# A change to a kernel

A Trainium2 kernel in Tile. Each change is traced through the code before it is run; then its result is given, and at the end why.

## The inputs

From the reference program:

~~~python
D_MODEL = 1024
BATCH = 1
SEQ = 128
DEPTH = 1
DEC_BATCH = 1
DEC_SEQ = 2048
PAST_LEN = 128
GRID_W = 64
W_BR = 512
N_BRANCH = 3
H_A = 4
DK = 128
DV = 128
CONV_K = 3
DELTA_CHUNK = 64
G_B = 4
CH_B = W_BR // G_B
CHUNK_B = 128
G_C = 4
CH_C = W_BR // G_C
N_IN = 3 * W_BR + 4 * H_A + 6 * W_BR + N_BRANCH * D_MODEL
EPS = 1e-6
kernel_name = 'hybrid_delta_sgu_fourier_flow_step'
_drawn_inputs = setup_inputs
def setup_inputs(seed: int = 0) -> dict:
    key = jax.random.key(seed)
    ks = jax.random.split(key, 24)
    nrm = lambda k, s: jax.random.normal(k, s, jnp.float32)
    dt = jnp.exp(jax.random.uniform(ks[8], (DEPTH, 2, H_A), jnp.float32) * (np.log(0.1) - np.log(0.001)) + np.log(0.001))
    return {
        'x_prompt': nrm(ks[0], (BATCH, SEQ, D_MODEL)),
        'x_sample': nrm(ks[1], (DEC_BATCH, DEC_SEQ, D_MODEL)),
        'state_delta': 0.5 * nrm(ks[2], (DEC_BATCH, DEPTH, 2, H_A, DK, DV)),
        'c': nrm(ks[3], (DEC_BATCH, D_MODEL)),
        'c_ctx': nrm(ks[4], (D_MODEL,)),
        'ln_g': 1.0 + 0.05 * nrm(ks[5], (DEPTH, D_MODEL)),
        'w_ada': 0.5 * D_MODEL ** -0.5 * nrm(ks[6], (DEPTH, D_MODEL, 3 * D_MODEL)),
        'b_ada': 0.02 * nrm(ks[7], (DEPTH, 3 * D_MODEL)),
        'w_in': D_MODEL ** -0.5 * nrm(ks[9], (DEPTH, D_MODEL, N_IN)),
        'conv_w': CONV_K ** -0.5 * nrm(ks[10], (DEPTH, CONV_K, 3 * W_BR)),
        'a_log': jnp.log(jax.random.uniform(ks[11], (DEPTH, 2, H_A), jnp.float32, 1.0, 16.0)),
        'dt_bias': dt + jnp.log(-jnp.expm1(-dt)),
        'o_norm_g': 1.0 + 0.05 * nrm(ks[12], (DEPTH, DV)),
        'sgu_norm_g': 1.0 + 0.05 * nrm(ks[13], (DEPTH, W_BR)),
        'w_spatial': CHUNK_B ** -0.5 * nrm(ks[14], (DEPTH, G_B, CHUNK_B, CHUNK_B)),
        'b_spatial': 1.0 + 0.02 * nrm(ks[15], (DEPTH, G_B, CHUNK_B)),
        'w_branch': W_BR ** -0.5 * nrm(ks[16], (DEPTH, N_BRANCH, W_BR, D_MODEL)),
        'w_out': D_MODEL ** -0.5 * nrm(ks[17], (DEPTH, D_MODEL, D_MODEL)),
        'final_g': 1.0 + 0.05 * nrm(ks[18], (D_MODEL,)),
    }
def setup_inputs(seed=0):
    import zlib
    import numpy as np
    out = dict(_drawn_inputs(seed))
    spreads = {}
    factors = {'state_delta': 4.312, 'o_norm_g': 8.0, 'sgu_norm_g': 8.0, 'b_spatial': 8.0}
    for name, (base, spread) in spreads.items():
        noise = np.random.default_rng([zlib.crc32(name.encode()), seed]).standard_normal(out[name].shape)
        drawn = base * np.exp(spread * noise) if base else spread * noise
        out[name] = __import__('jax').numpy.asarray(drawn.astype(out[name].dtype))
    for name, factor in factors.items():
        out[name] = (out[name] * factor).astype(out[name].dtype)
    return out
~~~

## The kernel

This version passes the check below. Parts that the changes do not touch are left out, as marked.

~~~python
import math
from contextlib import ExitStack
import numpy as np
import concourse.bass as bass
import concourse.tile as tile
from concourse import mybir
from concourse._compat import with_exitstack
F32 = mybir.dt.float32
F16 = mybir.dt.float16
I32 = mybir.dt.int32
BF16 = mybir.dt.bfloat16
AF = mybir.ActivationFunctionType
ALU = mybir.AluOpType
PSUM = bass.MemoryType.PSUM
DRAM = bass.MemoryType.DRAM
AX = mybir.AxisListType
P = 128
D = 1024
KT = 8
NS = 2048
NP = 128
NTOK = NS + NP
NCH = NTOK // P
H = 4
WB = 512
EPS = 1e-6
C_QKV, C_BD, C_ZA, C_U, C_V, C_ZB, C_XC, C_ZC, C_G = 0, 1536, 1552, 2064, 2576, 3088, 3600, 4112, 4624
QUOTA = 1.6
SCAN = 1.39
MT = 0.015
XB = 4
AD = (0, 2, 4, 6)
CQ = 545
FS = 4096.0
TBS = [(0, 512), (512, 512), (1024, 512), (1536, 512), (2048, 128)]
_CONSTS = [
# ... lines 37 to 41 left out
_COFF = {}
# ... lines 43 to 46 left out
_CW = _n
_CF = _COFF["dft2"][0]
# ... lines 49 to 69 left out
    for n_, (kind, k) in enumerate(planes):
# ... lines 71 to 84 left out
    def bd(ms):
        m = np.zeros((P, P))
        for n_, x in enumerate(ms):
            m[n_ * 32:(n_ + 1) * 32, n_ * 32:(n_ + 1) * 32] = x
        return m
# ... lines 90 to 98 left out
def hybrid_flow_kernel(ctx: ExitStack, tc: tile.TileContext, x_prompt, x_sample, state_delta, c, c_ctx, ln_g, w_ada,
# ... lines 100 to 102 left out
    V, A, G, PE, SY = nc.vector, nc.scalar, nc.gpsimd, nc.tensor, nc.sync
    uid, rot = [0], [0]
    def nm(s):
        uid[0] += 1
        return f"{s}_{uid[0]}"
    def pool(stack, name, bufs, **kw):
        return stack.enter_context(tc.tile_pool(name=name, bufs=bufs, **kw))
    def sb(pl, shape, tag, dt=F32, bufs=None):
        kw = {} if bufs is None else {"bufs": bufs}
        return pl.tile(list(shape), dt, tag=tag, name=nm(tag), **kw)
    cp = pool(ctx, "cp", 1)
    xnp = pool(ctx, "xnp", 1)
    wp = pool(ctx, "wp", 2)
    drp = pool(ctx, "drp", 1, space=DRAM)
    ps_mm = pool(ctx, "ps_mm", 3, space=PSUM)
    ps_d = [pool(ctx, f"ps_d{i}", 1, space=PSUM) for i in range(3)]
    ps_chain, ps_lev, ps_out = ps_d
    ps_x = pool(ctx, "ps_x", 2, space=PSUM)
    ep = pool(ctx, "ep", 2)
    def bank(pl, shape, tag="b"):
        if pl is ps_d:
            rot[0] += 1
            pl = ps_d[rot[0] % 3]
        return pl.tile(list(shape), F32, tag=tag, name=nm(tag))
    def dram(name, shape, dt=F32):
        return drp.tile(list(shape), dt, tag=name, name=name)
# ... lines 129 to 132 left out
    K = {n_: cst[:, a:b] for n_, (a, b) in _COFF.items() if b <= _CF}
# ... lines 134 to 138 left out
    def mm(out, l, r, start=True, stop=True):
        PE.matmul(out, l, r, start=start, stop=stop)
    def mm3(out, l, r):
        mm(out, l[0], r[0], True, False)
        mm(out, l[0], r[1], False, False)
        mm(out, l[1], r[0], False, True)
    def rsqrt(out, ss, mul, w):
        V.tensor_scalar(out, ss, mul, EPS, ALU.mult, ALU.add)
        G.tensor_tensor(out, out, mhalf.to_broadcast([P, w]), ALU.pow)
    def widened(ss, pl, tag):
        sb16 = sb(pl, [P, 1], tag + "b", BF16)
        V.tensor_copy(sb16, ss)
        return sb16
    def scales(ss, pl, tag, sb16=None):
        ps = bank(ps_x, [P, 1])
        mm(ps, ones16, widened(ss, pl, tag) if sb16 is None else sb16)
        t = sb(pl, [P, 4], tag)
        V.tensor_copy(t[:, 0:1], ps)
        h = t[:, 3:4].bitcast(I32)
        V.tensor_scalar(h, t[:, 0:1].bitcast(I32), 24, None, ALU.logical_shift_right)
        V.tensor_scalar(t[:, 1:2].bitcast(I32), h, -8388608.0, 204.0 * 8388608, ALU.mult, ALU.add)
        V.tensor_scalar(t[:, 2:3].bitcast(I32), h, 8388608.0, 50.0 * 8388608, ALU.mult, ALU.add)
        return t[:, 1:2], t[:, 2:3]
    def load_w(src, nkt, cols=P, hi=None, lo=None, tag="w", bufs=5):
        return convert(read_w(src, nkt, cols, tag), nkt, cols, hi, lo, tag, bufs)
    def read_w(src, nkt, cols=P, tag="w"):
        st = sb(wp, [P, nkt, cols], "wst" if cols == P else tag + "st", bufs=2 if cols == P else 1)
        SY.dma_start(st, src.rearrange("(k p) c -> p k c", p=P))
        return st
    def converting(w, st, nkt, cols=P, hi=None, lo=None, tag="w", bufs=5):
        wpool = bwp[0] if tag == "b" else wp
        if tag == "z":
# ... lines 171 to 174 left out
        w.hi = sb(wpool, [P, nkt, cols], tag + "hi", F16, bufs=bufs) if hi is None else hi
        w.lo = sb(wpool, [P, nkt, cols], tag + "lo", F16, bufs=bufs) if lo is None else lo
        ss = sb(wp, [P, 1], "wss", bufs=4)
        A.activation(w.lo, st, AF.Square, accum_out=ss)
# ... lines 179 to 187 left out
        w.inv = sb(wp, [P, 1], "winv", bufs=10)
        V.tensor_mul(w.inv, inv, isx)
        yield
        A.activation(w.hi, st, AF.Copy, scale=s)
        V.scalar_tensor_tensor(w.lo, st, s, w.hi, ALU.mult, ALU.subtract)
    def convert(st, nkt, *args, **kw):
        w = _W()
        for _ in converting(w, st, nkt, *args, **kw):
            pass
        return w
    xh = sb(xnp, [P, KT, NTOK], "xh", F16)
    xl = sb(xnp, [P, KT, NTOK], "xl", F16)
    def gemm_T(ps, w, c0, rh, rl, nkt=KT, start=True, stop=True):
        for k in range(nkt):
            mm(ps, w.hi[:, k, c0:c0 + P], rh[:, k, :], start and k == 0, False)
            mm(ps, w.hi[:, k, c0:c0 + P], rl[:, k, :], False, False)
            mm(ps, w.lo[:, k, c0:c0 + P], rh[:, k, :], False, stop and k == nkt - 1)
            if k % 2:
                pace.part(rh.shape[-1] / 400)
    def gemm_N(ps, lh, ll, w, c0, n, nkt=KT):
        for k in range(nkt):
            mm(ps, lh[:, k, :], w.hi[:, k, c0:c0 + n], k == 0, False)
            mm(ps, lh[:, k, :], w.lo[:, k, c0:c0 + n], False, False)
            mm(ps, ll[:, k, :], w.hi[:, k, c0:c0 + n], False, k == nkt - 1)
    w_in_, w_ada_, b_ada_ = w_in[0], w_ada[0], b_ada[0]
    xs_, xp_ = x_sample[0], x_prompt[0]
    def xrows(t0, n):
        return xs_[t0:t0 + n, :] if t0 < NS else xp_[t0 - NS:t0 - NS + n, :]
    wlist = []
# ... lines 217 to 222 left out
        for db in range(KT):
# ... lines 224 to 228 left out
    def read_next():
        if len(wread) < min(len(wdone) - len(wsteps) + 2, len(wlist)):
            src, nkt, tag, bufs = wlist[len(wread)]
            wread.append(read_w(src, nkt))
    def begin():
        i = len(wdone)
        if i >= goal[0] or (wlist[i][2] == "b" and not bwp):
            return False
        if len(wread) == i:
            read_next()
        wdone.append(_W())
        wsteps.append(converting(wdone[i], wread[i], wlist[i][1], tag=wlist[i][2], bufs=wlist[i][3]))
        return True
    def weight_step():
        if wlate[0] > 0:
            wlate[0] -= 1
            if wlate[0] == 0:
                read_next()
        if wsteps or begin():
            if next(wsteps[0], 1):
                wsteps.pop(0)
                wlate[0] = 2
    def fetch(upto):
        goal[0] = max(goal[0], min(upto, len(wlist)))
    def getw(n=1, ahead=0):
        i = wnext[0]
        wnext[0] += n
        fetch(i + n)
        while len(wdone) - len(wsteps) < i + n:
            weight_step()
        fetch(i + n + ahead)
        r = wdone[i:i + n]
        return r[0] if n == 1 else r
    def ahead(n):
        fetch(wnext[0] + n)
    class Pace:
        def __init__(self):
            self.gen, self.acc, self.quota, self.fine, self.given = None, 0.0, 1.0, False, 0.0
        def start(self, gen, quota):
            self.gen, self.acc, self.quota = gen, 0.0, quota
        def part(self, us):
            if self.fine:
                self.given += us
                self.steps(us)
        def tick(self, us):
            weight_step()
            self.steps(us - self.given)
            self.given = 0.0
        def steps(self, us):
            self.acc += us
            while self.gen is not None and self.acc >= self.quota:
                self.acc -= self.quota
                if next(self.gen, 0) == 0:
                    self.gen = None
        def drain(self):
            while self.gen is not None:
                if next(self.gen, 0) == 0:
                    self.gen = None
# ... lines 287 to 298 left out
    NPRM = 65
    prm = sb(p0p, [NPRM, P], "prm", bufs=1)
    pc = sb(cp, [P, NPRM], "pc")
    def columns():
        SY.dma_start(prm[0:8, :], ln_g.rearrange("o (k p) -> (o k) p", p=P))
        SY.dma_start(prm[8:44, :], conv_w[0].rearrange("t (k p) -> (t k) p", p=P))
        SY.dma_start(prm[44:48, :], sgu_norm_g.rearrange("o (k p) -> (o k) p", p=P))
        SY.dma_start(prm[48:49, :], o_norm_g)
        SY.dma_start(prm[49:65, :], b_ada[0, 0:2 * D].rearrange("(k p) -> k p", p=P))
        pp = bank(ps_x, [P, NPRM])
        PE.transpose(pp, prm, ident[:NPRM, :NPRM])
        V.tensor_copy(pc, pp)
# ... lines 311 to 317 left out
    def ada_sum(acc, st, ks, fresh=True):
        for g in range(2):
            for i, k in enumerate(ks):
                if i == 0 and fresh:
                    V.tensor_scalar(acc[:, g, :], st[:, i, :], scT[:, k, g:g + 1], None, ALU.mult)
                else:
                    V.scalar_tensor_tensor(acc[:, g, :], st[:, i, :], scT[:, k, g:g + 1], acc[:, g, :], ALU.mult, ALU.add)
    pa = bank(ps_x, [P, 16, 2])
    xts = {}
    def load_x(t0, tn):
        xt = sb(p0p, [P, tn // P, D], "xt")
        SY.dma_start(xt, xrows(t0, tn).rearrange("(j p) d -> p j d", p=P))
        xts[t0] = xt
# ... lines 331 to 334 left out
        ps = bank(ps_d, [2, 256])
# ... lines 336 to 362 left out
        sx, isx = scales(bss[:, 2:3], cp, "xsc")
# ... lines 364 to 380 left out
        jk = sb(p0p, [P, D], "jk", F16, bufs=1)
# ... lines 382 to 399 left out
            sg = sb(ep, [P, tn], "sg", bufs=4)
# ... lines 401 to 408 left out
    def h3(ap):
        return ap.rearrange("p (h x) -> p h x", h=H)
    LP = NTOK + 4
# ... lines 412 to 424 left out
    CN = _CW - _CF
    cf = sb(pool(cfs, "cfp", 1), [P, 2, CN], "cf", F16)
    def fourier_consts():
        for c0 in range(0, CN, WB):
            c1 = min(c0 + WB, CN)
            st = sb(ep, [P, c1 - c0], "st", bufs=3)
            SY.dma_start(st, consts[:, _CF + c0:_CF + c1])
            yield
            A.copy(cf[:, 0, c0:c1], st)
            V.tensor_tensor(cf[:, 1, c0:c1], st, cf[:, 0, c0:c1], ALU.subtract)
            yield
    v4s = ExitStack()
    v4p = pool(v4s, "v4p", 1)
    v4.extend(sb(v4p, [P, 4, KT, P], n_, F16) for n_ in ("v4hi", "v4lo"))
    a1 = ExitStack()
    a1p = pool(a1, "a1p", 2)
    def decays():
        pbs = sb(dq, [P, NCH, 16], "sq")
# ... lines 443 to 459 left out
        NH = 2 * NCH * H
# ... lines 461 to 474 left out
        A.activation(e0, e0, AF.Exp, scale=-1.0)
# ... lines 476 to 490 left out
        HN = NH // 2
# ... lines 492 to 507 left out
            gr = sb(a1p, [HN, P], "gr", bufs=1)
            V.tensor_copy(gr, pt)
            SY.dma_start(gamR[d], gr)
        negs = cst[:, _COFF["neg_f"][0]:_COFF["neg_b"][1]].rearrange("p (d o i) -> p d o i", d=2, o=1).to_broadcast([P, 2, H, P])
        def rows_of(t):
            if t % 5 in (0, 1):
                row = sb(dq, [P, 2, WB], "dc", bufs=2)
            elif t % 5 == 2:
                row = sb(dx, [P, 1024], "E").rearrange("p (d x) -> p d x", d=2)
            else:
                if t % 5 == 3:
                    xb[0] = sb(dx, [P, 2048], "XB")
                row = xb[0][:, (t % 5 - 3) * 1024:(t % 5 - 2) * 1024].rearrange("p (d x) -> p d x", d=2)
            row = row.rearrange("p d (h i) -> p d h i", h=H)
            for d in range(2):
                SY.dma_start(row[:, d], gamR[d, t * H:(t + 1) * H, :].rearrange("h (o i) -> o h i", o=1).to_broadcast([P, H, P]))
            return row
        def flush(t, row):
            A.activation(row, row, AF.Exp)
            A.dma_start(decD[t], row.rearrange("p d h i -> p d (h i)"))
# ... lines 528 to 573 left out
    wsn = sb(ep, [P, WB], "st", bufs=3).rearrange("p (g q) -> p g q", g=4)
# ... lines 575 to 585 left out
    GROUPS = [[16], list(range(0, 4)), list(range(4, 8)), list(range(8, 12)), list(range(12, 16))]
# ... lines 587 to 589 left out
    def chunk_off(t):
        return t * P if t < 16 else NS + 2
    def bc(col, n):
        return col.rearrange("p (h o) -> p h o", o=1).to_broadcast([P, H, n])
    d2 = pool(dl, "dqc", 1, side="right")
    def rows(part, t):
        x = sb(d2, [P, H, P], "kq" if part else "qr", bufs=3 if part else 2)
        SY.dma_start(x, qkvD[part * 4:part * 4 + 4, :, chunk_off(t):chunk_off(t) + P].rearrange("h p t -> p h t"))
        return x
    owed = []
    def late(dst, src):
        if owed:
            SY.dma_start(*owed.pop())
        if dst is not None:
            owed.append((dst, src))
    def prep(g, ci, t, nxt, held):
        tok = sb(dq, [P, 2, WB], "tok")
        ss = sb(dq, [P, 2, H], "ss2", bufs=2)
        cur = dict(held)
        def turned(part):
            ps = bank(ps_d, [P, WB])
            for h in range(H):
                PE.transpose(ps[:, hs(h)], cur[part][:, h, :], ident)
            return ps
        def norm(ps, i):
            sq = sb(dq, [P, WB], "sq")
            for h in range(H):
                A.activation(sq[:, hs(h)], ps[:, hs(h)], AF.Square, accum_out=ss[:, i, h:h + 1])
            V.tensor_scalar(ss[:, i, :], ss[:, i, :], EPS, None, ALU.add)
            G.tensor_tensor(ss[:, i, :], ss[:, i, :], mhalf.to_broadcast([P, H]), ALU.pow)
        def more(key, make):
            if nxt is not None:
                held[key] = make()
        more(1, lambda: rows(1, nxt))
        ps = turned(1)
# ... lines 625 to 638 left out
        T = sb(d2, [P, 2, WB], "T", F16)
        ps = bank(ps_d, [P, WB])
# ... lines 641 to 649 left out
        ps = bank(ps_d, [P, WB])
# ... lines 651 to 667 left out
        ps = bank(ps_d, [P, WB])
# ... lines 669 to 678 left out
    def decay_rows(t):
        dc = sb(dq, [P, 2, WB], "dc", bufs=2)
        SY.dma_start(dc, decD[t])
        return dc
    def base_inverse(g):
        nt = len(GROUPS[g])
        nb = 16 * nt
        XB = sb(dx, [P, 2048], "XB")
        X, tmp = XB[:, 0:1024], XB[:, 1024:2048]
        E = sb(dx, [P, 1024], "E")
# ... lines 689 to 694 left out
        for _ in range(8):
# ... lines 696 to 717 left out
    def zeroed(cols, tag):
        t = sb(dq, [P, cols], tag, F16)
        G.memset(t, 0.0)
        return t
    def level(d, t):
# ... lines 723 to 733 left out
        Rf, Tf, was = wide[k]
# ... lines 735 to 742 left out
        ES = Ef.rearrange("p (h b l w c) -> p h b l w c", h=H, b=4, l=2, w=2)
        wT, wR = 1 - d, d
        rows = lambda a, b: slice(64 * a + 32 * b, 64 * a + 32 * b + 32)
        first, second = slice(64 * a0, 64 * a0 + 64), slice(64 - 64 * a0, 128 - 64 * a0)
# ... lines 747 to 754 left out
        n_ = sb(dq, [P, 2, WB], "sn", F16, bufs=2)
        SY.dma_start(n_, nD[d][t])
        yield R16
        ps = bank(ps_l, [P, H, 2, 32])
# ... lines 759 to 761 left out
        src = ps[0:32].rearrange("p h a c -> p (h a c)")
# ... lines 763 to 770 left out
        ps = bank(ps_l, [P, 384])
# ... lines 772 to 778 left out
        yield R16
        def negated(hi, lo, src):
            A.activation(hi, src, AF.Copy, scale=-1.0 / FS)
            V.scalar_tensor_tensor(lo, src, -1.0 / FS, hi, ALU.mult, ALU.subtract)
# ... lines 783 to 786 left out
        ps = bank(ps_l, [P, H, 64])
        for h in range(H):
            mm3(ps[:, h], [n_[:, l, hs(h)] for l in range(2)], [T16[:, h, l].rearrange("p b c -> p (b c)") for l in range(2)])
        Q = q_hi[0]
# ... lines 791 to 794 left out
        A.activation(Qv[second, 0], ps[second], AF.Copy, scale=1.0 / FS)
        V.scalar_tensor_tensor(Qv[second, 1], ps[second], 1.0 / FS, Qv[second, 0], ALU.mult, ALU.subtract)
        yield R16
        ps = bank(ps_l, [P, H, 2, 32])
# ... lines 799 to 803 left out
    pair = lambda t_, h: (t_[:, 0, hs(h)], t_[:, 1, hs(h)])
    def split(t_, src, scale=1.0):
        A.activation(t_[:, 0, :], src, AF.Copy, scale=scale)
        V.scalar_tensor_tensor(t_[:, 1, :], src, scale, t_[:, 0, :], ALU.mult, ALU.subtract)
# ... lines 808 to 816 left out
        ps = bank(ps_out, [P, WB])
# ... lines 818 to 829 left out
    def scan():
        order = [(d, s_, t) for d in range(2) for s_, t in enumerate([16] + (list(range(16)) if d == 0 else list(range(15, -1, -1))))]
# ... lines 832 to 844 left out
        loaded = step_loads(0)
        lev = level(0, 16)
        R = next(lev)
        for _ in range(14):
# ... lines 849 to 857 left out
        for i_, (d, s_, t) in enumerate(order):
            if s_ == 0:
                S = S16 = None
# ... lines 861 to 913 left out
                    st = sb(dq, [P, WB], "of")
# ... lines 915 to 932 left out
        for _ in att:
            yield 1
    def finish(t, o):
        of = sb(dq, [P, WB], "of")
        SY.dma_start(of, ofD[t])
        G.tensor_tensor(o, o, of, ALU.add)
        ss = sb(dq, [P, H], "oss")
# ... lines 940 to 945 left out
        ps = bank(ps_out, [P, WB])
# ... lines 947 to 950 left out
        A.activation(of, o, AF.Square, accum_out=oss[0][:, t:t + 1])
# ... lines 952 to 974 left out
        held = {1: rows(1, 16), 2: rows(2, 16), 0: rows(0, 16), "dc": decay_rows(16)}
        yield from bounds()
        base = iter(())
        for i_, (g, ci, t) in enumerate(seq):
# ... lines 979 to 999 left out
        for _ in scan():
# ... lines 1001 to 1004 left out
    pace.start(delta(), QUOTA)
    def silu_unit(ti, w, by=None):
        t0, tn = TBS[ti]
        ps = bank(ps_mm, [P, tn])
        gemm_T(ps, w, 0, xh[:, :, t0:t0 + tn], xl[:, :, t0:t0 + tn])
        sg = sb(ep, [P, tn], "sg", bufs=4)
        with tc.high_priority():
            A.activation(sg, ps, AF.Sigmoid, scale=w.inv)
        with tc.high_priority():
            V.scalar_tensor_tensor(sg, ps, w.inv if by is None else by, sg, ALU.mult, ALU.mult)
        return sg
    def gate_unit(n, g, ti, w, src, sg=None, own=False):
        t0, tn = TBS[ti]
        if sg is None:
            own = True
            sg = silu_unit(ti, w)
        o = sb(ep, [P, tn], "st", bufs=3)
        G.tensor_tensor(o, sg, src, ALU.mult)
        A.activation(sg, o, AF.Square, accum_out=oss[n][:, g * 5 + ti:g * 5 + ti + 1])
        G.dma_start(obD[n][g, :, t0:t0 + tn], o)
        pace.tick(tn / 100 if own else 0.2)
# ... lines 1026 to 1032 left out
    ps = bank(ps_x, [P, 4, P])
# ... lines 1034 to 1039 left out
    def spatial(t, vn):
        vs = sb(bp, [P, 4, P], "vs", bufs=4)
        ps = bank(ps_x, [P, 4, P])
        for g in range(4):
            mm(ps[:, g, :], vn[:, g, :], wsT[:, g, :])
        for g in range(4):
            V.scalar_tensor_tensor(vs[:, g, :], ps[:, g, :], sgug(g), bsp[:, g, :], ALU.mult, ALU.add)
        vout.append((t, vs))
    def vstore():
        t, vs = vout.pop(0)
        SY.dma_start(vsD[:, :, t * P:(t + 1) * P].rearrange("g p t -> p g t"), vs)
    vout, vprev = [], None
    for t in range(NCH):
        ps = bank(ps_mm, [P, 4, P])
# ... lines 1054 to 1058 left out
        vn = sb(ep, [P, WB], "sg", bufs=4).rearrange("p (i c) -> p i c", i=4)
        with tc.high_priority():
            V.tensor_tensor(vn, ps, vinv.rearrange("p (i o) -> p i o", o=1).to_broadcast([P, 4, P]), ALU.mult)
        sq = sb(ep, [P, WB], "st", bufs=3)
        ss = sb(bp, [P, 1], "vss", bufs=3)
# ... lines 1064 to 1086 left out
        uw, zw = getw(2, 2)
# ... lines 1088 to 1102 left out
    for n_, (a, b) in _COFF.items():
# ... lines 1104 to 1110 left out
    XS, YS, PS_ = 2.0 ** -15, 2.0 ** -3, 2.0 ** -4
    for g in range(4):
        xw, zw = getw(2, 2)
        for gh in range(1):
# ... lines 1115 to 1151 left out
            def rows_in(q4):
                ps = bank(ps_x, [P, 4, P])
                for qq in range(4):
                    pl = q4 * 4 + qq
                    mm3(ps[:, qq, :], [Y1[:, l, pl * 4:pl * 4 + 4, :].rearrange("p a r -> p (a r)") for l in range(2)], K["dfth"])
                X2 = X2s[q4 % 2]
                for part, d_, s_ in ((0, slice(0, 65), slice(0, 65)), (1, slice(1, 64), slice(65, P))):
                    A.copy(X2[:, 0, :, part, d_], ps[:, :, s_])
                    V.tensor_tensor(X2[:, 1, :, part, d_], ps[:, :, s_], X2[:, 0, :, part, d_], ALU.subtract)
                V.tensor_copy(X2[:, :, :, 0, 127:64:-1], X2[:, :, :, 0, 1:64])
                V.tensor_scalar(X2[:, :, :, 1, 127:64:-1], X2[:, :, :, 1, 1:64], -1.0, None, ALU.mult)
                return X2
            def rows_out(q4, X2):
                pu = bank(ps_mm, [P, 4, P])
                for qq in range(4):
                    ca, cb = ("rc", "rms") if qq < 2 else (("rxa", "rxb") if (q4, qq) == (0, 2) else ("rms", "rmc"))
                    for i_, c_ in enumerate((ca, cb)):
                        x_, k_ = [X2[:, l, qq, i_, :] for l in range(2)], K[c_]
                        mm(pu[:, qq, :], x_[0], k_[0], i_ == 0, False)
                        mm(pu[:, qq, :], x_[0], k_[1], False, False)
                        mm(pu[:, qq, :], x_[1], k_[0], False, i_ == 1)
                us = sb(fp, [P, 8, 32], "us", bufs=2)
                A.copy(us.rearrange("p k r -> p (k r)"), pu[:, 2:4].rearrange("p a r -> p (a r)"))
                uc = pu[:, 0:2].rearrange("p a (k r) -> p (a k) r", r=32)
                k0, k1 = max(1, 8 * q4), 8 * q4 + 8
                n0 = k0 - 8 * q4
                V.tensor_tensor(yv[:, k0:k1, :], uc[:, n0:8, :], us[:, n0:8, :], ALU.add)
                V.tensor_tensor(yv[:, 64 - k0:64 - k1:-1, :], uc[:, n0:8, :], us[:, n0:8, :], ALU.subtract)
                if n0:
                    A.copy(yv[:, 0, :], uc[:, 0, :])
                    A.copy(yv[:, 32, :], us[:, 0, :])
            yp = columns_of(*prev)
            fronts, held = [], None
            for q4 in range(5):
                if q4 < 3:
                    fronts.append(silu_unit(q4, zw, zc))
                    pace.tick(4.0)
                nx = rows_in(q4) if q4 < 4 else None
                if held is not None:
                    rows_out(q4 - 1, held)
                    pace.tick(2.5)
                held = nx
                if q4 == 2:
                    ps = bank(ps_x, [P, P])
                    for i_, kc in enumerate(([k_[:, 0:P] for k_ in K["dftcs"]], K["dftms"])):
                        y_ = [yp[:, l, i_ * P:(i_ + 1) * P] for l in range(2)]
                        mm(ps, kc[0], y_[0], i_ == 0, False)
                        mm(ps, kc[0], y_[1], False, False)
                        mm(ps, kc[1], y_[0], False, i_ == 1)
                    A.activation(yT[:, NS:NTOK], ps, AF.Copy, scale=YS / PS_)
            for ti, (t0, tn) in enumerate(TBS):
                gate_unit(2, g, ti, zw, yT[:, t0:t0 + tn], fronts[ti] if ti < 3 else silu_unit(ti, zw, zc), ti > 2)
    fs.close()
    cfs.close()
    dxs.close()
    mD = dram("mrg", [KT, P, NTOK])
    HALVES = [(0, 1024, TBS[0:2]), (1024, 1152, TBS[2:])]
    ms_ = ExitStack()
    bwp.append(pool(ms_, "bwp", 1))
    big = pool(ms_, "big", 1)
    o16 = sb(big, [P, 2, 4, NTOK], "big", F16)
    def branch_scale(n, cols):
        ss = sb(ep, [P, 1], "bss2")
        V.tensor_reduce(ss, oss[n][:, 0:cols], AX.X, ALU.add)
        return scales(ss, ep, "bsc")
    def branch_block(n, s, t0, tn):
        for g in range(4):
            st = sb(ep, [P, tn], "st", bufs=3)
            SY.dma_start(st, obD[n][g, :, t0:t0 + tn])
            yield
            A.activation(o16[:, 0, g, t0:t0 + tn], st, AF.Copy, scale=s)
            V.scalar_tensor_tensor(o16[:, 1, g, t0:t0 + tn], st, s, o16[:, 0, g, t0:t0 + tn], ALU.mult, ALU.subtract)
    def merge(n, first, inv, each=None, halves=HALVES, mid=None, then=None):
        steps, sinv = iter(()), None
        for db in range(KT):
            gw, bw = getw(2, 2)
            binv = sb(ep, [P, 2], "binv")
            V.tensor_mul(binv[:, 0:1], inv, bw.inv)
            V.tensor_mul(binv[:, 1:2], binv[:, 0:1], sx)
            if each is not None:
                each(db)
            if db == KT - 1 and then is not None:
                s_, sinv = branch_scale(*then)
            for h0, hn, tbs in halves:
                mrow = sb(big, [P, hn], "mrow", bufs=2)
                if not first:
                    SY.dma_start(mrow, mD[db][:, h0:h0 + hn])
                if each is not None and (n == 0 or db > 3):
                    next(gates, 0)
                for t0, tn in tbs:
                    if first and db == 0:
                        for tb in TBS[0:2] if t0 == 0 else TBS[TBS.index((t0, tn)) + 1:][:1]:
                            for _ in branch_block(n, s1_, *tb):
                                pass
                    ps = bank(ps_mm, [P, tn])
                    gemm_T(ps, gw, 0, xh[:, :, t0:t0 + tn], xl[:, :, t0:t0 + tn])
                    sg = sb(ep, [P, tn], "sg", bufs=4)
                    with tc.high_priority():
                        A.activation(sg, ps, AF.Sigmoid, scale=gw.inv)
                    ps = bank(ps_mm, [P, tn])
                    gemm_T(ps, bw, 0, o16[:, 0, :, t0:t0 + tn], o16[:, 1, :, t0:t0 + tn], nkt=4)
                    mr = mrow[:, t0 - h0:t0 - h0 + tn]
                    if first:
                        with tc.high_priority():
                            V.scalar_tensor_tensor(mr, ps, binv[:, 1:2], sg, ALU.mult, ALU.mult)
                    else:
                        with tc.high_priority():
                            V.scalar_tensor_tensor(sg, ps, binv[:, 1:2], sg, ALU.mult, ALU.mult)
                        G.tensor_tensor(mr, mr, sg, ALU.add)
                    pace.tick(tn * MT)
                    if sinv is not None:
                        for _ in steps:
                            pass
                        steps = branch_block(then[0], s_, t0, tn)
                        next(steps, 0)
                (SY if first else G).dma_start(mD[db][:, h0:h0 + hn], mrow)
                if mid is not None and db == KT - 1:
                    mid(h0)
        for _ in steps:
            pass
        return sinv
    gateD = dram("gate", [2, D])
    def gate_rows():
        for blk in range(4):
            cs = slice(2 * D + blk * 256, 2 * D + (blk + 1) * 256)
            acc = sb(ep, [P, 512], "sg", bufs=4).rearrange("p (g c) -> p g c", g=2)
            for k0 in range(0, KT, 4):
                st = sb(wp, [P, 4, 256], "wst", bufs=2)
                SY.dma_start(st, w_ada_[k0 * P:(k0 + 4) * P, cs].rearrange("(k p) c -> p k c", p=P))
                yield 1
                ada_sum(acc, st, range(k0, k0 + 4), k0 == 0)
                yield 1
            gr = sb(ep, [P, 512], "st", bufs=3)[0:2, 0:256]
            SY.dma_start(gr, b_ada_[None, cs].to_broadcast([2, 256]))
            ps = bank(ps_x, [2, 256])
            for g in range(2):
                mm(ps, sel[:, g, :], acc[:, g, :], g == 0, g == 1)
            V.tensor_add(gr, ps, gr)
            SY.dma_start(gateD[:, blk * 256:(blk + 1) * 256], gr)
    gates = gate_rows()
    s1_, inv_ = branch_scale(1, 20)
    inv_ = merge(1, True, inv_, then=(2, 20))
    def finish_delta(db):
        if db == KT - 1:
            pace.drain()
    inv_ = merge(2, False, inv_, finish_delta, then=(0, 17))
    cs_.close()
    orp = pool(ctx, "orp", 1, side="right")
    whi = sb(orp, [P, KT, D], "wohi", F16)
    wlo = sb(orp, [P, KT, D], "wolo", F16)
    winv = sb(orp, [P, KT], "winv8")
    def out_w(i):
        w = load_w(w_out[0][:, i * P:(i + 1) * P], KT, hi=whi[:, :, i * P:(i + 1) * P], lo=wlo[:, :, i * P:(i + 1) * P])
        V.tensor_mul(winv[:, i:i + 1], w.inv, sx)
    def out_prep(t, pl, tag, hl=None):
        mt = sb(pl, [P, KT, P], tag, bufs=2)
        SY.dma_start(mt, mD[:, :, t * P:(t + 1) * P].rearrange("k p t -> p k t"))
        if hl is None:
            mh = sb(orp, [P, KT, P], "mh", F16, bufs=3)
            ml = sb(orp, [P, KT, P], "ml", F16, bufs=3)
        else:
            mh = sb(wp, [P, KT, P], "whi", F16, bufs=4)
            ml = sb(wp, [P, KT, P], "wlo", F16, bufs=4)
        ss = sb(orp, [P, 1], "mss", bufs=2)
        with tc.high_priority():
            A.activation(ml, mt, AF.Square, accum_out=ss)
            s, inv = scales(ss, orp, "msc")
            A.activation(mh, mt, AF.Copy, scale=s)
            V.scalar_tensor_tensor(ml, mt, s, mh, ALU.mult, ALU.subtract)
        inv8 = sb(orp, [P, KT], "inv8", bufs=6)
        V.tensor_scalar(inv8, winv, inv, None, ALU.mult)
        return mh, ml, inv8
    pre, gp = [], []
    def half_gate(i):
        t = sb(ep, [P, 512], "st", bufs=3)
        SY.dma_start(t, gateD[1:2, i * 512:(i + 1) * 512].to_broadcast([P, 512]))
        gp.append(t)
    def ahead_out(h0):
        if h0:
            for i, t in enumerate(order[:5]):
                pre.append(out_prep(t, *((wp, "wst") if i % 3 else (big, "mrow")), None if i < 3 else wp))
            for i in range(2):
                half_gate(i)
                scale_gate(gp[i], gp[i], pre[0][2][:, 4 * i:4 * i + 4])
    def scale_gate(out, src, inv):
        k = inv.shape[-1]
        G.tensor_tensor(out.rearrange("p (k x) -> p k x", k=k), src.rearrange("p (k x) -> p k x", k=k),
                        inv.rearrange("p (k o) -> p k o", o=1).to_broadcast([P, k, P]), ALU.mult)
    order = [16] + list(range(8, 16)) + list(range(8))
    def tail(db):
        out_w(db)
        if db == KT - 1:
            for _ in gates:
                pass
    merge(0, False, inv_, tail, HALVES[::-1], ahead_out)
    ms_.close()
    wo = _W()
    wo.hi, wo.lo = whi, wlo
    op = pool(ctx, "op", 2)
    gb = sb(op, [P, D], "gb", bufs=1)
    SY.dma_start(gb, gateD[0:1, :].to_broadcast([P, D]))
    fg = sb(op, [P, D], "fg", bufs=1)
    SY.dma_start(fg, final_g[None, :].to_broadcast([P, D]))
    part = sb(op, [P, 2], "part", bufs=1)
    for i_, t in enumerate(order):
        mh, ml, inv8 = pre[i_]
        xr = sb(op, [P, D], "xr")
        SY.dma_start(xr, xrows(t * P, P))
        hh = sb(op, [P, D], "hh")
        if i_:
            gt = sb(op, [P, D], "gt")
            scale_gate(gt, gb, inv8)
        for i in range(2):
            cs = slice(i * 512, (i + 1) * 512)
            ps = bank(ps_mm, [P, 512])
            gemm_N(ps, mh, ml, wo, i * 512, 512)
            dst, gc = (hh[:, cs], gt[:, cs]) if i_ else (gp[i], gp[i])
            with tc.high_priority():
                V.tensor_tensor(dst, ps, gc, ALU.mult)
            (V if i_ == 16 else G).tensor_tensor(hh[:, cs], dst, xr[:, cs], ALU.add)
            if i_ == 16:
                A.activation(xr[:, cs], hh[:, cs], AF.Square, accum_out=part[:, i:i + 1])
        if i_ < 12:
            pre.append(out_prep(order[i_ + 5], op, "mt"))
        ss2 = sb(op, [P, 1], "hss")
        if i_ == 16:
            G.tensor_tensor(ss2, part[:, 0:1], part[:, 1:2], ALU.add)
        else:
            A.activation(xr, hh, AF.Square, accum_out=ss2)
        rsqrt(ss2, ss2, 1.0 / D, 1)
        for cs in ([slice(0, 512), slice(512, D)] if i_ == 16 else [slice(0, D)]):
            V.scalar_tensor_tensor(hh[:, cs], hh[:, cs], ss2, fg[:, cs], ALU.mult, ALU.mult)
            SY.dma_start(y_sample[0, t * P:(t + 1) * P, cs] if t < 16 else y_prompt[0, :, cs], hh[:, cs])
_INS = ['x_prompt', 'x_sample', 'state_delta', 'c', 'c_ctx', 'ln_g', 'w_ada', 'b_ada', 'w_in', 'conv_w', 'a_log',
        'dt_bias', 'o_norm_g', 'sgu_norm_g', 'w_spatial', 'b_spatial', 'w_branch', 'w_out', 'final_g']
_OUTS = [((1, NP, D), 'float32'), ((1, NS, D), 'float32'), ((1, 1, 2, H, P, P), 'float32')]
def kernel(**inputs):
    import numpy as _np
    import concourse.bacc as _bacc
    import concourse.tile as _tile
    from concourse import mybir as _mybir
    from concourse.bass_utils import run_bass_kernel_spmd as _run
    nc = _bacc.Bacc("TRN2", target_bir_lowering=False, num_devices=1)
    arrays, args = {}, []
    for name in _INS + ["consts"]:
        a = _const_array() if name == "consts" else _np.ascontiguousarray(inputs[name])
        arrays[f"in_{name}_dram"] = a
        args.append(nc.dram_tensor(f"in_{name}_dram", a.shape, _mybir.dt.from_np(a.dtype), kind="ExternalInput").ap())
    for i, (shape, dtype) in enumerate(_OUTS):
        dt = _mybir.dt.from_np(_np.dtype(dtype))
        args.append(nc.dram_tensor(f"out_{i}_dram", shape, dt, kind="ExternalOutput").ap())
    with _tile.TileContext(nc, schedule_with_timeline_sim=True) as tc:
        hybrid_flow_kernel(tc, *args)
    r = _run(nc, [arrays], core_ids=[0])
    return tuple(r.results[0][f"out_{i}_dram"] for i in range(len(_OUTS)))
~~~

## The check

Each version is built for the chip and then run in the instruction-level simulator with its race detector on. The run must end, and the outputs must be finite and agree with the reference within bounds. A version can fail by a data race, a semaphore race, a deadlock, NaN or inf, wrong values, a read of memory that it has not written, or a refusal by the build. The simulator fills memory that was never written with NaN and refuses most reads of bytes that still belong to an earlier tile. Tile gives a tile its slot at its first write; tiles of one tag take their slots in the order in which the code first writes them, while other ready work may be reordered; a deadlock over slots is found when the kernel is built. The race detector takes semaphore waits and drains, with what follows from them, as order. Queue order serves between TensorE's matmuls and transposes, except in the row-tile case below; on another engine it does not order a compute instruction's write after an earlier compute instruction's read, whatever the distance. It also counts as data races, when nothing orders them, two engines on one PSUM bank and 32-partition quadrant, reads included; two matmuls from different row tiles of one tiling mode into one bank and quadrant; and two Pool instructions in which different Q7 cores both read or both write the same 16 partitions, the cores being counted from each operand's start partition. A wait on an engine's compute instruction covers its earlier compute instructions. Most reads of SBUF or PSUM bytes last written under another tensor's name are refused, padding included.

## Change 1, to the kernel above

~~~diff
--- before.py
+++ after.py
@@ -1221,7 +1221,7 @@
             yield
             A.activation(o16[:, 0, g, t0:t0 + tn], st, AF.Copy, scale=s)
             V.scalar_tensor_tensor(o16[:, 1, g, t0:t0 + tn], st, s, o16[:, 0, g, t0:t0 + tn], ALU.mult, ALU.subtract)
-    def merge(n, first, inv, each=None, halves=HALVES, mid=None, then=None):
+    def merge(n, first, inv, each=None, halves=HALVES, mid=None, then=None, work=iter(())):
         steps, sinv = iter(()), None
         for db in range(KT):
             gw, bw = getw(2, 2)
@@ -1236,7 +1236,7 @@
                 mrow = sb(big, [P, hn], "mrow", bufs=2)
                 if not first:
                     SY.dma_start(mrow, mD[db][:, h0:h0 + hn])
-                if each is not None and (n == 0 or db > 3):
+                if each is not None and n and db > 3:
                     next(gates, 0)
                 for t0, tn in tbs:
                     if first and db == 0:
@@ -1259,6 +1259,7 @@
                             V.scalar_tensor_tensor(sg, ps, binv[:, 1:2], sg, ALU.mult, ALU.mult)
                         G.tensor_tensor(mr, mr, sg, ALU.add)
                     pace.tick(tn * MT)
+                    next(work, 0)
                     if sinv is not None:
                         for _ in steps:
                             pass
@@ -1297,91 +1298,246 @@
     inv_ = merge(2, False, inv_, finish_delta, then=(0, 17))
     cs_.close()
     orp = pool(ctx, "orp", 1, side="right")
-    whi = sb(orp, [P, KT, D], "wohi", F16)
-    wlo = sb(orp, [P, KT, D], "wolo", F16)
-    winv = sb(orp, [P, KT], "winv8")
-    def out_w(i):
-        w = load_w(w_out[0][:, i * P:(i + 1) * P], KT, hi=whi[:, :, i * P:(i + 1) * P], lo=wlo[:, :, i * P:(i + 1) * P])
-        V.tensor_mul(winv[:, i:i + 1], w.inv, sx)
-    def out_prep(t, pl, tag, hl=None):
-        mt = sb(pl, [P, KT, P], tag, bufs=2)
+    gq = sb(orp, [P, 4, 4, 2, 4, P], "gq", F16)
+    wos = sb(orp, [P, KT + 1], "wos")
+    uinv = sb(orp, [P, KT], "uinv")
+    twD = dram("tw", [P, 3, 4, 1024], F16)
+    uD = dram("uw", [KT, P, 2, 1024], F16)
+    wsc, gatec = [], []
+    kept = tc.keep_in_program_order
+    def half16():
+        return sb(orp, [P, KT, P], "t16", F16, bufs=2)
+    def block(i):
+        st = sb(orp, [P, KT, P], "ost", bufs=3)
+        SY.dma_start(st, w_out[0][:, i * P:(i + 1) * P].rearrange("(k p) c -> p k c", p=P))
+        gr = sb(orp, [P, P], "ogr", bufs=3)
+        SY.dma_start(gr, gateD[0:1, i * P:(i + 1) * P].to_broadcast([P, P]))
+        return i, st, gr.rearrange("p (o c) -> p o c", o=1).to_broadcast([P, KT, P])
+    def squared(i, st, gr):
+        ss = sb(orp, [P, 1], "uss", bufs=2)
+        kept(A.activation(half16(), st, AF.Square, accum_out=ss))
+        us_, inv = scales(ss, orp, "usc2")
+        V.tensor_copy(uinv[:, i:i + 1], inv)
+        return i, st, gr, us_
+    def ungated(i, st, gr, us_):
+        hi, lo = half16(), half16()
+        kept(A.activation(hi, st, AF.Copy, scale=us_))
+        kept(V.scalar_tensor_tensor(lo, st, us_, hi, ALU.mult, ALU.subtract))
+        for l, t in enumerate((hi, lo)):
+            SY.dma_start(uD[i][:, l], t.rearrange("p k c -> p (k c)"))
+        kept(V.tensor_tensor(st, st, gr, ALU.mult))
+        kept(A.activation(half16(), st, AF.Square, accum_out=wos[:, i:i + 1]))
+    def paired(hi, lo, src):
+        kept(A.copy(hi, src))
+        kept(V.tensor_tensor(lo, src, hi, ALU.subtract))
+    def stored(n, j, src):
+        t = sb(orp, [P, 2, 4, P], "t16", F16, bufs=2)
+        paired(t[:, 0], t[:, 1], src)
+        SY.dma_start(twD[:, n, j], t.rearrange("p l k c -> p (l k c)"))
+    def quarters(i, st, gr):
+        j = i % 4
+        kept(V.scalar_tensor_tensor(st, st, wsc[0], gr, ALU.mult, ALU.mult))
+        if i < 4:
+            paired(gq[:, 0:2, j, 0], gq[:, 0:2, j, 1], st.rearrange("p (n k) c -> p n k c", n=2))
+            yield
+            return
+        x_, y_ = st[:, 0:4], st[:, 4:8]
+        sub = lambda out, a, b: kept(V.tensor_tensor(out, a, b, ALU.subtract))
+        paired(gq[:, 2, j, 0], gq[:, 2, j, 1], y_)
+        t = sb(ep, [P, 4, P], "st", bufs=3)
+        sub(t, y_, x_)
+        stored(1, j, t)
+        yield
+        sub(x_, x_, gq[:, 0, j, 0])
+        sub(x_, x_, gq[:, 0, j, 1])
+        stored(0, j, x_)
+        sub(y_, y_, x_)
+        yield
+        paired(gq[:, 3, j, 0], gq[:, 3, j, 1], y_)
+        sub(x_, gq[:, 1, j, 0], y_)
+        kept(V.tensor_tensor(x_, x_, gq[:, 1, j, 1], ALU.add))
+        stored(2, j, x_)
+        yield
+    def out_weights():
+        for _ in gates:
+            yield
+        read, sq = None, None
+        for i in range(KT + 2):
+            was, sq = sq, squared(*read) if read is not None else None
+            read = block(i) if i < KT else None
+            if was is not None:
+                ungated(*was)
+            yield
+        order_ = [0, 4, 1, 5, 2, 6, 3, 7]
+        nxt = block(order_[0])
+        V.tensor_reduce(wos[:, KT:KT + 1], wos[:, 0:KT], AX.X, ALU.add)
+        wsc.extend(scales(wos[:, KT:KT + 1], orp, "osc"))
+        yield
+        for i in order_[1:] + [None]:
+            now, nxt = nxt, block(i) if i is not None else None
+            yield from quarters(*now)
+        for i in range(2):
+            gatec.append(sb(ep, [P, 512], "st", bufs=3))
+            SY.dma_start(gatec[i], gateD[1:2, i * 512:(i + 1) * 512].to_broadcast([P, 512]))
+    def m_load(t, pl, tag):
+        mt = sb(pl, [P, KT, P], tag, bufs=4 if tag == "mt" else 2)
         SY.dma_start(mt, mD[:, :, t * P:(t + 1) * P].rearrange("k p t -> p k t"))
-        if hl is None:
-            mh = sb(orp, [P, KT, P], "mh", F16, bufs=3)
-            ml = sb(orp, [P, KT, P], "ml", F16, bufs=3)
-        else:
-            mh = sb(wp, [P, KT, P], "whi", F16, bufs=4)
-            ml = sb(wp, [P, KT, P], "wlo", F16, bufs=4)
-        ss = sb(orp, [P, 1], "mss", bufs=2)
-        with tc.high_priority():
-            A.activation(ml, mt, AF.Square, accum_out=ss)
-            s, inv = scales(ss, orp, "msc")
-            A.activation(mh, mt, AF.Copy, scale=s)
-            V.scalar_tensor_tensor(ml, mt, s, mh, ALU.mult, ALU.subtract)
-        inv8 = sb(orp, [P, KT], "inv8", bufs=6)
-        V.tensor_scalar(inv8, winv, inv, None, ALU.mult)
-        return mh, ml, inv8
-    pre, gp = [], []
-    def half_gate(i):
-        t = sb(ep, [P, 512], "st", bufs=3)
-        SY.dma_start(t, gateD[1:2, i * 512:(i + 1) * 512].to_broadcast([P, 512]))
-        gp.append(t)
+        return mt
+    def m_scale(mts, by=None):
+        jk = half16()
+        ss = sb(orp, [P, 3], "mss", bufs=2)
+        for i, mt in enumerate(mts):
+            A.activation(jk, mt, AF.Square, accum_out=ss[:, i:i + 1])
+        if len(mts) > 1:
+            V.tensor_add(ss[:, 2:3], ss[:, 0:1], ss[:, 1:2])
+        s, inv = scales(ss[:, 2:3] if len(mts) > 1 else ss[:, 0:1], orp, "msc")
+        minv = sb(orp, [P, 1], "minv", bufs=3)
+        V.tensor_copy(minv, inv) if by is None else V.tensor_mul(minv, inv, by)
+        return s, minv
+    def halved(hi, lo, src, s):
+        A.activation(hi, src, AF.Copy, scale=s)
+        V.scalar_tensor_tensor(lo, src, s, hi, ALU.mult, ALU.subtract)
+    def pair_sums(a, b):
+        s, minv = m_scale([a, b], wsc[1])
+        yield
+        sf = [sb(orp, [P, 2, 4, P], "ost", bufs=3) for _ in range(2)]
+        a11, a12, a21, a22 = a[:, 0:4], a[:, 4:8], b[:, 0:4], b[:, 4:8]
+        G.tensor_tensor(sf[0][:, 0], a21, a22, ALU.add)
+        G.tensor_tensor(sf[0][:, 1], sf[0][:, 0], a11, ALU.subtract)
+        G.tensor_tensor(sf[1][:, 0], a11, a21, ALU.subtract)
+        G.tensor_tensor(sf[1][:, 1], a12, sf[0][:, 1], ALU.subtract)
+        summed.append((a, b, sf, s, minv))
+    def pair_operands(i, a, b, sf, s, minv):
+        v = xl.rearrange("p k t -> p (k t)")[:, (i % 2) * 7168:(i % 2 + 1) * 7168].rearrange("p (l s k c) -> p l s k c", l=2, s=7, k=4)
+        operands.append((v, minv))
+        halved(v[:, 0, 0:2].rearrange("p s k c -> p (s k) c"), v[:, 1, 0:2].rearrange("p s k c -> p (s k) c"), a, s)
+        yield
+        for h in range(2):
+            halved(v[:, 0, 3 + 2 * h:5 + 2 * h], v[:, 1, 3 + 2 * h:5 + 2 * h], sf[h], s)
+            yield
+        halved(v[:, 0, 2], v[:, 1, 2], b[:, 4:8], s)
+        yield
+    def run(gen):
+        for _ in gen:
+            pass
+    summed, operands = [], []
+    PAIRS = [(t, t + 1) for t in list(range(8, 16, 2)) + list(range(0, 8, 2))]
     def ahead_out(h0):
         if h0:
-            for i, t in enumerate(order[:5]):
-                pre.append(out_prep(t, *((wp, "wst") if i % 3 else (big, "mrow")), None if i < 3 else wp))
-            for i in range(2):
-                half_gate(i)
-                scale_gate(gp[i], gp[i], pre[0][2][:, 4 * i:4 * i + 4])
-    def scale_gate(out, src, inv):
-        k = inv.shape[-1]
-        G.tensor_tensor(out.rearrange("p (k x) -> p k x", k=k), src.rearrange("p (k x) -> p k x", k=k),
-                        inv.rearrange("p (k o) -> p k o", o=1).to_broadcast([P, k, P]), ALU.mult)
-    order = [16] + list(range(8, 16)) + list(range(8))
-    def tail(db):
-        out_w(db)
-        if db == KT - 1:
-            for _ in gates:
-                pass
-    merge(0, False, inv_, tail, HALVES[::-1], ahead_out)
+            run(pair_sums(*[m_load(t, wp, "wst") for t in PAIRS[0]]))
+    work = out_weights()
+    merge(0, False, inv_, None, HALVES[::-1], ahead_out, work=work)
     ms_.close()
-    wo = _W()
-    wo.hi, wo.lo = whi, wlo
+    with tc.high_priority():
+        run(pair_operands(0, *summed[0]))
+    tw = xh.rearrange("p k t -> p (k t)")[:, 0:12288].rearrange("p (n j l k c) -> p n j l k c", n=3, j=4, l=2, k=4)
+    for n in range(3):
+        SY.dma_start(tw[:, n].rearrange("p j l k c -> p j (l k c)"), twD[:, n])
     op = pool(ctx, "op", 2)
-    gb = sb(op, [P, D], "gb", bufs=1)
-    SY.dma_start(gb, gateD[0:1, :].to_broadcast([P, D]))
+    loaded = [m_load(t, op, "mt") for t in PAIRS[1]]
+    def rows_of(t):
+        hh = sb(op, [P, D], "hh", bufs=5)
+        SY.dma_start(hh, xrows(t * P, P))
+        return hh
     fg = sb(op, [P, D], "fg", bufs=1)
-    SY.dma_start(fg, final_g[None, :].to_broadcast([P, D]))
-    part = sb(op, [P, 2], "part", bufs=1)
-    for i_, t in enumerate(order):
-        mh, ml, inv8 = pre[i_]
-        xr = sb(op, [P, D], "xr")
-        SY.dma_start(xr, xrows(t * P, P))
-        hh = sb(op, [P, D], "hh")
-        if i_:
-            gt = sb(op, [P, D], "gt")
-            scale_gate(gt, gb, inv8)
-        for i in range(2):
-            cs = slice(i * 512, (i + 1) * 512)
-            ps = bank(ps_mm, [P, 512])
-            gemm_N(ps, mh, ml, wo, i * 512, 512)
-            dst, gc = (hh[:, cs], gt[:, cs]) if i_ else (gp[i], gp[i])
-            with tc.high_priority():
-                V.tensor_tensor(dst, ps, gc, ALU.mult)
-            (V if i_ == 16 else G).tensor_tensor(hh[:, cs], dst, xr[:, cs], ALU.add)
-            if i_ == 16:
-                A.activation(xr[:, cs], hh[:, cs], AF.Square, accum_out=part[:, i:i + 1])
-        if i_ < 12:
-            pre.append(out_prep(order[i_ + 5], op, "mt"))
+    jk = sb(op, [P, D], "ojk", F16, bufs=1)
+    def final(hh, t, sq=None):
         ss2 = sb(op, [P, 1], "hss")
-        if i_ == 16:
-            G.tensor_tensor(ss2, part[:, 0:1], part[:, 1:2], ALU.add)
+        if sq is None:
+            A.activation(jk, hh, AF.Square, accum_out=ss2)
         else:
-            A.activation(xr, hh, AF.Square, accum_out=ss2)
+            G.tensor_tensor(ss2, sq[:, 0:1], sq[:, 1:2], ALU.add)
         rsqrt(ss2, ss2, 1.0 / D, 1)
-        for cs in ([slice(0, 512), slice(512, D)] if i_ == 16 else [slice(0, D)]):
+        for cs in ([slice(0, D)] if sq is None else [slice(0, 512), slice(512, D)]):
             V.scalar_tensor_tensor(hh[:, cs], hh[:, cs], ss2, fg[:, cs], ALU.mult, ALU.mult)
             SY.dma_start(y_sample[0, t * P:(t + 1) * P, cs] if t < 16 else y_prompt[0, :, cs], hh[:, cs])
+    L, R = slice(0, 512), slice(512, D)
+    for i_, (ta, tb) in enumerate(PAIRS):
+        v, minv = operands[i_]
+        ha, hb = rows_of(ta), rows_of(tb)
+        if i_ == 0:
+            SY.dma_start(fg, final_g[None, :].to_broadcast([P, D]))
+        def coming():
+            if i_ == 0:
+                yield from pair_sums(*loaded)
+            nx = [m_load(t, op, "mt") for t in PAIRS[i_ + 2]] if i_ + 2 < len(PAIRS) else None
+            if i_ + 1 < len(PAIRS):
+                yield from pair_operands(i_ + 1, *summed[i_ + 1])
+            if nx is not None:
+                yield from pair_sums(*nx)
+        ahead_ = coming()
+        def formed(slot, w):
+            rot[0] += 1
+            ps = bank(ps_mm if rot[0] % 2 else ps_d, [P, 512])
+            for k in range(4):
+                mm(ps, v[:, 0, slot, k, :], w[:, :, 0, k, :], k == 0, False)
+                mm(ps, v[:, 0, slot, k, :], w[:, :, 1, k, :], False, False)
+                mm(ps, v[:, 1, slot, k, :], w[:, :, 0, k, :], False, k == 3)
+            next(ahead_, 0)
+            return ps
+        def held(ps):
+            t = sb(ep, [P, 512], "sg", bufs=4)
+            with tc.high_priority():
+                A.activation(t, ps, AF.Copy, scale=minv)
+            return t
+        def joined(dst, ps, other):
+            with tc.high_priority():
+                V.scalar_tensor_tensor(dst, ps, minv, other, ALU.mult, ALU.add)
+            return dst
+        def added(dst, src):
+            G.tensor_tensor(dst, dst, src, ALU.add)
+        temp = lambda: sb(ep, [P, 512], "sg", bufs=4)
+        u1 = held(formed(0, gq[:, 0]))
+        added(ha[:, L], u1)
+        u2 = joined(temp(), formed(4, gq[:, 3]), u1)
+        added(ha[:, R], u2)
+        joined(ha[:, L], formed(1, gq[:, 1]), ha[:, L])
+        u5 = held(formed(3, tw[:, 0]))
+        added(ha[:, R], u5)
+        u3 = joined(temp(), formed(5, tw[:, 1]), u2)
+        added(hb[:, L], u3)
+        joined(ha[:, R], formed(6, gq[:, 2]), ha[:, R])
+        final(ha, ta)
+        added(u5, u3)
+        added(hb[:, R], u5)
+        joined(hb[:, L], formed(2, tw[:, 2]), hb[:, L])
+        final(hb, tb)
+        run(ahead_)
+        if i_ == len(PAIRS) - 3:
+            mt = m_load(16, op, "mt")
+            s, minv = m_scale([mt])
+            mh, ml = half16(), half16()
+            halved(mh, ml, mt, s)
+            inv8 = sb(orp, [P, KT], "inv8")
+            V.tensor_scalar(inv8, uinv, minv, None, ALU.mult)
+            for i in range(2):
+                g3 = lambda t_: t_.rearrange("p (k x) -> p k x", k=4)
+                G.tensor_tensor(g3(gatec[i]), g3(gatec[i]), inv8[:, 4 * i:4 * i + 4].rearrange("p (k o) -> p k o", o=1).to_broadcast([P, 4, P]), ALU.mult)
+            h16 = rows_of(16)
+            ublocks = []
+        if i_ >= len(PAIRS) - 2:
+            for i in range(4):
+                if i_ == len(PAIRS) - 2:
+                    ub = [sb(wp, [P, KT, P], n_, F16, bufs=4) for n_ in ("whi", "wlo")]
+                    for l in range(2):
+                        SY.dma_start(ub[l].rearrange("p k c -> p (k c)"), uD[i][:, l])
+                else:
+                    t = sb(op, [P, 2, KT, P], "mt", F16, bufs=4)
+                    SY.dma_start(t.rearrange("p l k c -> p l (k c)"), uD[4 + i])
+                    ub = [t[:, l] for l in range(2)]
+                ublocks.append(ub)
+    part = sb(op, [P, 2], "part", bufs=1)
+    for i, cs in enumerate((L, R)):
+        ps = bank(ps_mm, [P, 4, P])
+        for b_ in range(4):
+            wb = _W()
+            wb.hi, wb.lo = ublocks[4 * i + b_]
+            gemm_N(ps[:, b_], mh, ml, wb, 0, P)
+        with tc.high_priority():
+            V.tensor_tensor(gatec[i], ps.rearrange("p b c -> p (b c)"), gatec[i], ALU.mult)
+        V.tensor_tensor(h16[:, cs], gatec[i], h16[:, cs], ALU.add)
+        A.activation(jk[:, cs], h16[:, cs], AF.Square, accum_out=part[:, i:i + 1])
+    final(h16, 16, part)
 _INS = ['x_prompt', 'x_sample', 'state_delta', 'c', 'c_ctx', 'ln_g', 'w_ada', 'b_ada', 'w_in', 'conv_w', 'a_log',
         'dt_bias', 'o_norm_g', 'sgu_norm_g', 'w_spatial', 'b_spatial', 'w_branch', 'w_out', 'final_g']
 _OUTS = [((1, NP, D), 'float32'), ((1, NS, D), 'float32'), ((1, 1, 2, H, P, P), 'float32')]
~~~

### Trace

1. The hunks, in order.
- `merge` gains the parameter `work=iter(())`.
- The gate step becomes `each is not None and n and db > 3`, so `merge(0)` no longer steps `gates` there.
- `next(work, 0)` runs once per token block.
- `whi`, `wlo`, `winv`, `out_w`, `out_prep`, `half_gate`, `scale_gate` and `tail` go. New in `orp`: `gq`, `wos`, `uinv`, tags `t16` (2), `ost` (3), `ogr` (3), `minv` (3). New DRAM tiles: `twD`, `uD`. New generator `out_weights`, which fills `wsc` and `gatec` (ep tag `st`).
- `pair_sums` and `pair_operands` use `ost` and `xl`; the view `tw` lies over `xh`.
- `merge(0, ...)` gets `work`; the drain `for _ in gates: pass` is removed with `tail`.
- The output loop becomes 8 pairs with seven products each (`ps_mm`, `ps_d`, tags `sg`, `mt` 4, `hh` 5); chunk 16 goes through `uD`, `whi`/`wlo` and `mt`.

2. Does `out_weights` finish inside `merge(0)`? No `run(work)` follows, so only `next(work, 0)` drives it.
- Calls: `HALVES[::-1]` has 3 + 2 token blocks per `db`, so 8 × 5 = 40.
- `gate_rows` has 4 blocks × 2 × 2 = 16 yields. `merge(2)` steps it for db 4..7, two halves each: 8. Eight yields remain; block 3's tail and its `gateD` store run on the resume that exhausts it.
- `out_weights` yields: 8 (gates) + 10 (`range(KT + 2)`) + 1 (after `wsc.extend`) + `quarters`: 4 × 1 + 4 × 3 = 16. Total 35.
- Call 36 runs the two `gatec` loads and ends. 36 ≤ 40, so it is complete.
- `ahead_out(1024)` needs `wsc[1]` after call 38 (db 7: 35 + 3); `wsc` was filled at call 19.
- All `gateD` stores are issued by call 9; the first `block(0)` read follows in that same call. The removed drain is replaced.

3. Tag `st` (ep, 3 slots). Call 36 falls at db = 7, first token block. In `merge(0)` `then` is None, so `sinv` is None and no `branch_block` starts there. The last `quarters` tile `t` of tag `st` is read by `stored(1, j, t)` before that. After `gatec[0]` and `gatec[1]` no printed line allocates `st`: `held` and `temp` use `sg`. Two long-lived tiles in three slots block nothing.

4. Tag `ost` (3 slots, 4096 bytes each).
- Loop trip i: `squared(block i-1)`, `block(i)`, `ungated(block i-2)`. Three live; block i takes the slot of i-3, finished a trip earlier. `ogr` follows the same pattern.
- Trip 9 ungates block 7; `wos[:, 0:8]` is fully written before `tensor_reduce`.
- `pair_sums` takes two `sf`. Pair p+2's `sf[0]` gets the free slot; its `sf[1]` needs pair p+1's `sf[0]`, read in `pair_operands(p+1)`, which `coming` issues earlier. Pair 1's needs pair 0's, read by `run(pair_operands(0, ...))` before the loop. No cycle.

5. Tag `t16` (2 slots, 2048 bytes). In `ungated`, `hi` and `lo` fill both; the junk `half16()` waits for the DMA of `hi`, issued before it. `mh, ml = half16(), half16()` at i_ = 5 hold both slots to the end. Does a later `m_scale` ask for a third? `pair_sums` runs for `i_ + 2 < 8`, last at i_ = 5, and `run(ahead_)` precedes the `mh` block. `mh` and `ml` take the slots of two finished junk tiles. `final` uses `ojk`. Closed.

6. Tags `mt` (4), `minv` (3), `hh` (5).
- `mt`: pair 1, then pair 2 at i_ = 0. Pair 3 (i_ = 1) takes pair 1's slots, last read in `pair_operands(1)` during i_ = 0. At i_ = 5 pair 7 takes pair 5's; chunk 16 takes pair 6's first slot, read in `pair_operands(6)` in the same trip. At i_ = 7 four `uD` tiles take pair 6b, 7a, 7b and chunk 16, all read by then. Shape [2, 8, 128] fp16 = 4096 bytes, equal to the slot.
- `minv`: pair p+2's tile takes pair p-1's slot. Chunk 16's takes pair 5's, after `final(hb, tb)`. The rebinding of `minv` is overwritten by `operands[i_]` next trip.
- `hh`: `h16` is held while pairs 6 and 7 cycle through the other four slots.
- `sg`: u1, u2, u5, u3 are four tiles in four slots. `whi`/`wlo`: four each, after the last merge weights.

7. The views over `xl` and `xh`. 2 × 7168 = 14336 and 12288 are both ≤ 8 × 2176 = 17408. Both keep their tensor names, so no foreign-name read arises, and Tile orders the writes after the merge matmuls' reads. All seven slots are written for both `l`: 0-1, 3-4, 5-6, 2. `pair_operands(i_+1)` writes the other parity than the matmuls of i_. `twD[:, n, j]` is written for n 0..2, j 0..3.

8. The algebra. B11, B21 = `gq0`, `gq1`; B12 = x, B22 = y = `gq2`.
- `tw1` = B22 − B12; `tw0` = T1 = B12 − B11; `gq3` = T2 = B22 − T1; `tw2` = B21 − T2. The order 0,4,1,5 writes `gq[:, 0:2, j]` first.
- Slots: 0 A11, 1 A12, 2 A22, 3 S1 = A21+A22, 4 S2 = S1−A11, 5 S3 = A11−A21, 6 S4 = A12−S2.
- C11 = A11B11 + A12B21. C12 = u2 + S1T1 + S4B22 with u2 = A11B11 + S2T2. C22 = u3 + S1T1 with u3 = u2 + S3(B22−B12). C21 = u3 + A22(B21−T2). This is the Winograd form.
- Scalar check, all A = 1, B = (1,2;3,4): S1 = 2, S2 = 1, S3 = 0, S4 = 0, T1 = 1, T2 = 3; u2 = 4, u5 = 2, C12 = 6, C22 = 6, C21 = 4 + 0 = 4, C11 = 4. Correct.
- `added(u5, u3)` comes after `added(ha[:, R], u5)`.

9. Scales. The old `winv = w.inv * sx` with `w.inv = inv * isx` is plain `inv` (the `sx`, `isx` line is a reciprocal pair from `scales`); `uinv` is that. Pairs use `inv * wsc[1]`; tag `osc` is allocated once. `scales` brings the norm to about 2^13.5..2^14.5; sums of up to four elements stay within a small multiple, under 65504. Row 0 of `gateD` goes to samples, row 1 to chunk 16, as before.

10. Operand legality. GpSimd touches only SBUF. `joined` has one PSUM input. The moving operand `w[:, :, 0, k, :]` is [128, 4, 128] = 512 columns, one bank, steps 1024 elements. `gq[:, 0:2, j, 0]` has three free dims. In the chunk-16 bank each `ps[:, b_]` group closes before the next `start`, which clears bits and keeps data, as the Trainium skill "PSUM — Partial Sum Buffer" states. How the builder treats `tc.keep_in_program_order` on these instructions, the Trainium skill does not say.

11. Space. `orp` old: 32 + 6 + 6 = 44 KiB. New: `gq` 32768, `t16` 4096, `ost` 12288, `ogr` 1536 bytes plus small tiles, about 50 KiB: 6 KiB more while `big` is open. `op` old: 4 + 4 + 8 × 4 = 40 KiB; new: 16 + 20 + 4 + 2 = 42 KiB, opened after `big` and `bwp` close. The total cannot be formed: the lines that open and size several pools are left out.

12. Weighing. No certain fault appears: the generator count fits (36 of 40), every tag ring closes, the algebra holds. Remaining possibilities, in rank: the 6 KiB growth of `orp` (refusal), a slot cycle from `kept` ordering, extra rounding in the seven-product form, which hi/lo pairs keep small. The riskiest new access is the write into `xl` under running matmuls, closed by `(i % 2) * 7168` and Tile's tracking of the same tile. The forecast is a pass.

Verdict before the run: it passes the check (chance of passing: 77 in 100).

### Result

The version deadlocked.

~~~text
DeadlockException: Deadlock detected!
Tile ost_2931_23963 (needed by I-23964, InstDMACopy from kernel.py::1312) is waiting for a slot of tag 'ost' of pool 'orp' (bufs=3); all of that tag's slots are held by ost_2883_23739, ost_2898_23811, ost_2913_23882.
Tile ogr_2932_23965 (needed by I-23966, InstDMACopy from kernel.py::1314) is waiting for a slot of tag 'ogr' of pool 'orp' (bufs=3); all of that tag's slots are held by ogr_2884_23741, ogr_2899_23813, ogr_2914_23884.
Tile usc2_2912_23876 (needed by I-23877, InstTensorCopy from kernel.py::156) is waiting for a slot of tag 'usc2' of pool 'orp' (bufs=1); all of that tag's slots are held by usc2_2897_23805.
Tile wst_3005_24324 (needed by I-24325, InstDMACopy from kernel.py::166) is waiting for a slot of tag 'wst' of pool 'wp' (bufs=2); all of that tag's slots are held by wst_2921_23937, wst_2969_24163.
Tile mrow_3047_24543 (needed by I-24544, InstDMACopy from kernel.py::1238) is waiting for a slot of tag 'mrow' of pool 'big' (bufs=2); all of that tag's slots are held by mrow_2985_24208, mrow_3024_24413.
If the tiles on a line above must be live at the same time, raise bufs= for their tag or give some of them another tag.
  line 1559, in kernel: with _tile.TileContext(nc, schedule_with_timeline_sim=True) as tc:
~~~

## Why change 1 failed

Another version passed the same check. Against the failing version:

~~~diff
--- before.py
+++ after.py
@@ -1318,7 +1318,9 @@
         kept(A.activation(half16(), st, AF.Square, accum_out=ss))
         us_, inv = scales(ss, orp, "usc2")
         V.tensor_copy(uinv[:, i:i + 1], inv)
-        return i, st, gr, us_
+        us1 = sb(orp, [P, 1], "us1", bufs=2)
+        V.tensor_copy(us1, us_)
+        return i, st, gr, us1
     def ungated(i, st, gr, us_):
         hi, lo = half16(), half16()
         kept(A.activation(hi, st, AF.Copy, scale=us_))
~~~

The build finds a slot cycle on tag `usc2`. In `scales`, `t = sb(pl, [P, 4], tag)` passes no `bufs` and `orp` is `pool(ctx, "orp", 1, ...)`, so the tag has one slot (message: bufs=1). `squared` returns `us_`, a view of that tile.

`out_weights` runs `squared(*read)` before `ungated(*was)`. On trip i = 2, `squared` of block 1 needs usc2_2912 for `V.tensor_copy(t[:, 0:1], ps)` while usc2_2897 still holds block 0's scale. Its last readers are traced later, in `ungated`, among them `kept(V.scalar_tensor_tensor(lo, st, us_, hi, ...))`.

The deciding rule, from the message: tiles live together need a slot each. Reordering could free the slot, but `kept` likely holds that read behind the waiting copy on VectorE; the message does not name this edge, and removing `kept` was not run. ost_2931 and ogr_2932 (block 3) wait for block 0's slots, freed only by `ungated`; `wst` and `mrow` are likely downstream.

In the passing kernel `out_prep` read `s` and `inv` of `msc` before its next `scales` call.

The repair copies `us_` into `us1` with `bufs=2` inside `squared`, so `usc2` dies there, and at most two `us1` are live. That is a cure.

On a chip. The build stops while the instructions are being ordered, so no program exists and nothing reaches a chip.

The trace in hindsight. Step 4 wrote out the deciding order, "`squared(block i-1)`, `block(i)`, `ungated(block i-2)`", but counted slots only for `ost` and `ogr`. No step visited `usc2`, and step 1 omitted it from the new tags; it is allocated inside `scales`. Step 9 checked the sibling, "tag `osc` is allocated once", and not this tag, allocated eight times.

The unchecked assumption was that `us_` in `return i, st, gr, us_` survives the next `squared`. The printed `sb(pl, [P, 4], tag)` and `pool(ctx, "orp", 1, ...)` give one slot for two live tiles at i = 2.

Step 12's "every tag ring closes" is false, and step 4's "finished a trip earlier" holds for trace order only, since the build never schedules `ungated` of block 0 to its end. Step 12 listed "a slot cycle from `kept` ordering" without searching for one. The counts 35, 36 and 40 recount correctly. The 6 KiB growth of `orp` stands in the passing version and is no fault.

To carry over. When a change pipelines a loop so that a helper's returned view is read after the helper's next call, find the tag and `bufs` of the tile allocated inside the helper and count how many are live at once, above all where the late readers are wrapped in `tc.keep_in_program_order`.
